# two-layer hybrid decoder step with feed-forward, windowed attention, retention, norms

A Trainium2 kernel in Tile, and a series of changes to it. Each change is traced through the code, then its result is given.

Each layer runs a feed-forward block, a mixer of windowed attention and retention, and a second feed-forward block over 304 token columns, 288 once the last layer's mixer raises `T0`, with x held in SBUF as eight feature blocks. Weights arrive on SP into four `raw` slots, ACT and DVE split them into `hi` and `lo` halves, and `mm3` forms each weight product with three matmuls into PSUM banks. `Post` keeps the first output half in `yg`, the second in its banks and the summed squares in `acc`; `step` then forms x scaled by s plus the gained output, and `unscale` later divides s out. Attention, retention and rotation work is queued in `A`, `R` and `later` and issued between matmuls. Tracked accesses supply the semaphores, a tile's slot is freed by its last accessor, and `tc.manual_schedule()` keeps the code's order on each engine.

## The inputs

The reference program's inputs, by name, type and shape:

~~~text
x_prompt: float32 [1, 256, 1024]
x_sample: float32 [1, 32, 1024]
cache_swa_k: float32 [2, 1, 128, 2, 64]
cache_swa_v: float32 [2, 1, 128, 2, 64]
state_ret: float32 [2, 1, 8, 64, 64]
meta_tokens: float32 [16, 1024]
w_in: float32 [2, 1024, 2816]
w_out: float32 [2, 1024, 1024]
attn_sinks: float32 [2, 8]
ffn1_w_in: float32 [2, 1024, 5632]
ffn1_w_out: float32 [2, 2816, 1024]
ffn2_w_in: float32 [2, 1024, 5632]
ffn2_w_out: float32 [2, 2816, 1024]
norm_ffn1_pre: float32 [2, 1024]
norm_ffn1_post: float32 [2, 1024]
norm_mix_pre: float32 [2, 1024]
norm_mix_post: float32 [2, 1024]
norm_ffn2_pre: float32 [2, 1024]
norm_ffn2_post: float32 [2, 1024]
final_norm: float32 [1024]
~~~

## The kernel

This version passes the check below. Parts that the changes do not touch are left out, as marked.

~~~python
from contextlib import ExitStack
import numpy as np
import concourse.bass as bass
import concourse.tile as tile
from concourse import mybir
from concourse._compat import with_exitstack
F32 = mybir.dt.float32
F32R = mybir.dt.float32r
ACTF = mybir.ActivationFunctionType
ALU = mybir.AluOpType
AXX = mybir.AxisListType.X
P = 128
DM = 1024
KD = DM // P
DEPTH = 2
NMETA = 16
SEQ = 256
DEC = 32
CH = 64
N = NMETA + SEQ + DEC
SA = NMETA + SEQ
DFF = 2816
KF = DFF // P
INW = 2816
H = 8
HD = 64
TEND = SEQ + CH
EPS = 1e-6
TT = ((0, 128), (128, 128), (256, 48))
C_RK, C_RQ, C_RV, C_Q, C_K, C_G = 1280, 768, 1792, 0, 512, 2304
WIN = {1: (0, 80), 2: (0, 144), 3: (16, 208), 4: (80, 272)}
VP = {"E": (0, 80), "F": (80, 144), "G": (16, 144), "I": (144, 272), "S": (272, 304)}
PIECES = {1: (("E", 80),), 2: (("E", 80), ("F", 64)), 3: (("G", 128), ("I", 64)), 4: (("F", 64), ("I", 128))}
BUFS = 10
AHEAD = 8
RAWS = 4
def shape_tables():
    pos = np.concatenate([np.arange(CH - NMETA, TEND), np.arange(DEC)]).astype(np.float64)
    f = 10000.0 ** (-np.arange(HD // 2, dtype=np.float64) / (HD // 2))
    fr = np.tile(f, 4)
# ... lines 41 to 70 left out
def tile_hybrid_step(ctx, tc, I, O):
    nc = tc.nc
    PE, ACT, DVE, POOL, SP = nc.tensor, nc.scalar, nc.vector, nc.gpsimd, nc.sync
    const = ctx.enter_context(tc.tile_pool(name="const", bufs=1))
    wp = ctx.enter_context(tc.tile_pool(name="wp", bufs=1))
    ap = ctx.enter_context(tc.tile_pool(name="ap", bufs=1))
    ps = ctx.enter_context(tc.tile_pool(name="ps", bufs=8, space=bass.MemoryType.PSUM))
    ctx.enter_context(tc.manual_schedule())
    def bank():
        return ps.tile([P, 512], F32, tag="bk", name="bk")
    chunks = []
    def ch_ffn_in(w):
        v = w.rearrange("(k p) (s c) -> p k s c", p=P, s=2)
        for g in range(KF // 2):
            for kk in range(KD // 2):
                chunks.append((v[:, 2 * kk:2 * kk + 2, :, g * 256:(g + 1) * 256], dict(k=2, s=2)))
    def ch_cols(w, c0, nk):
        v = w.rearrange("(k p) c -> p k c", p=P)
        for kk in range(nk // 2):
            chunks.append((v[:, 2 * kk:2 * kk + 2, c0:c0 + 512], dict(k=2)))
    def ch_pair(w, c0):
        v = w.rearrange("(k p) c -> p k c", p=P)
        for kk in range(KD // 4):
            chunks.append((v[:, 4 * kk:4 * kk + 4, c0:c0 + 256], dict(k=4)))
    def ch_qkv(w):
        v = w[:, 0:1024].rearrange("(k p) (s c) -> p k s c", p=P, s=2)
        for kk in range(KD // 2):
            chunks.append((v[:, 2 * kk:2 * kk + 2, :, 0:256], dict(k=2, s=2)))
    for l in range(DEPTH):
        ch_ffn_in(I["ffn1_w_in"][l])
        ch_cols(I["ffn1_w_out"][l], 0, KF)
        ch_cols(I["ffn1_w_out"][l], 512, KF)
        ch_qkv(I["w_in"][l])
        for c0 in (C_Q + 256, C_RK, C_RQ, C_RV, C_RK + 256, C_RQ + 256, C_RV + 256, C_G, C_G + 256):
            ch_pair(I["w_in"][l], c0)
        ch_cols(I["w_out"][l], 0, KD)
        ch_cols(I["w_out"][l], 512, KD)
        ch_ffn_in(I["ffn2_w_in"][l])
        ch_cols(I["ffn2_w_out"][l], 0, KF)
        ch_cols(I["ffn2_w_out"][l], 512, KF)
    raws, split = {}, {}
    st = {"dma": 0, "split": 0, "use": 0, "free": 0, "cap": 1 << 30, "ramp": 0}
    def load_to(c):
        while st["dma"] < min(c, len(chunks)):
            src, dims = chunks[st["dma"]]
            r = wp.tile([P, 1024], F32, tag="raw", bufs=RAWS, name="raw")
            if "s" in dims:
                v = r.rearrange("p (k s c) -> p k s c", **dims)
                for s in range(2):
                    SP.dma_start(out=v[:, :, s], in_=src[:, :, s])
            else:
                SP.dma_start(out=r.rearrange("p (k c) -> p k c", **dims), in_=src)
            raws[st["dma"]] = r
            st["dma"] += 1
    def split_one():
# ... lines 126 to 128 left out
        hi = wp.tile([P, 512], F32R, tag="hi", bufs=BUFS, name="hi")
        lo = wp.tile([P, 512], F32R, tag="lo", bufs=BUFS, name="lo")
        ACT.activation(out=hi, in_=r, func=ACTF.Copy)
        DVE.tensor_tensor(out=lo, in0=r, in1=hi.bitcast(F32), op=ALU.subtract)
        split[i] = (hi, lo)
# ... lines 134 to 137 left out
    def advance(most=2):
        while most and st["split"] < min(st["free"] + AHEAD, 2 * len(chunks)) and st["split"] < st["cap"]:
            split_one()
            most -= 1
    def piece():
        i = st["use"]
        st["use"] += 1
        while st["split"] <= i:
            split_one()
        return split.pop(i)
# ... lines 148 to 150 left out
    A, R = threads["a"], threads["r"]
# ... lines 152 to 159 left out
    def flush():
        while later:
            later.pop(0)[1]()
        while threads["a"] or threads["r"]:
            for q in threads.values():
                if q:
                    q.pop(0)[0]()
    def mm3(out, w, c, xh, xl, first, last):
        hi, lo = w
        a, b = hi[:, c * P:(c + 1) * P], lo[:, c * P:(c + 1) * P]
        PE.matmul(out=out, lhsT=a, rhs=xh, start=first, stop=False)
        PE.matmul(out=out, lhsT=b, rhs=xh, start=False, stop=False)
        PE.matmul(out=out, lhsT=a, rhs=xl, start=False, stop=last)
    def group4(nk, xh, xl, n, order, done):
        bk = [bank() for _ in range(4)]
        for k in range(nk - 2):
# ... lines 176 to 190 left out
    def group2(xh, xl, n, done):
        bk = [bank() for _ in range(2)]
        for k in range(6):
            if k % 2 == 0:
                w = piece()
            for m in range(2):
                mm3(bk[m][:, :n], w, (k % 2) * 2 + m, xh(k), xl(k), k == 0, False)
            st["free"] += k % 2
            tick(775)
        w = piece()
        for m in range(2):
            for k in range(6, 8):
                mm3(bk[m][:, :n], w, (k % 2) * 2 + m, xh(k), xl(k), False, k == 7)
            done(m, bk)
            st["free"] += m
            tick(775)
    def cload(name, shape, eng=ACT):
        t = const.tile(shape, F32, name="c_" + name)
        eng.dma_start(out=t, in_=I[name])
        return t
    ident = cload("ident", [P, P])
    x = ap.tile([P, KD, N], F32, tag="x", name="x")
    gcol = const.tile([P, 96], F32, name="gcol")
    ones = const.tile([P, P], F32, name="ones")
    DVE.memset(ones, 1.0)
    epst = const.tile([P, 1], F32, name="epst")
    DVE.memset(epst, EPS)
    with tc.tile_pool(name="xin", bufs=1, reuse_waits="tile") as xin:
        xtok = [xin.tile([P, DM], F32, name=f"xt{t}") for t in range(3)]
        gr = xin.tile([16, P], F32, name="gr")
# ... lines 221 to 228 left out
        for _ in range(12):
            PE.matmul(out=warm[:, 0:P], lhsT=ones, rhs=ones, start=True, stop=True)
        def x_in(hf):
            for t, (t0, tn) in enumerate(TT):
                b = bank()
# ... lines 234 to 247 left out
        x_in(1)
    def gain(i, l, k):
        c = 16 * i + 8 * l + k
        return gcol[:, c:c + 1]
    rot = const.tile([P, 2, N], F32, name="rot")
    kdec = const.tile([P, 4, H], F32, name="kdec")
    gqt = const.tile([P, 4, DEC], F32, name="gqt")
    fint = const.tile([P, 8], F32, name="fint")
    blk = const.tile([P, P], F32, name="blk")
    sinkp = const.tile([P, DEPTH, 4], F32, name="sinkp")
    sinks = const.tile([P, DEPTH, 2], F32, name="sinks")
    sinkm = const.tile([P, 2], F32, name="sinkm")
    nsinkp = const.tile([P, DEPTH, 4], F32, name="nsinkp")
    nsinks = const.tile([P, DEPTH, 2], F32, name="nsinks")
    nsinkm = const.tile([P, 2], F32, name="nsinkm")
    sk = I["attn_sinks"]
    def sink_ap(off, dims):
        return bass.AP(tensor=sk.tensor, offset=off, ap=dims)
    gr5 = const.tile([80, P], F32, name="gr5")
    def late_gains():
        gb = bank()
        PE.transpose(out=gb[:, 0:80], in_=gr5, identity=ident[0:80, 0:80])
        DVE.tensor_copy(gcol[:, 16:96], gb[:, 0:80])
        for i in (1, 5):
            DVE.tensor_scalar(out=gcol[:, 16 * i:16 * i + 16], in0=gcol[:, 16 * i:16 * i + 16], scalar1=0.5,
                              scalar2=None, op0=ALU.mult)
# ... lines 274 to 288 left out
    def new_act():
        return [ap.tile([P, 4, N], F32R, tag="act", bufs=4, name="act") for _ in range(4)]
    def act_hi(k, ua, pre):
        ACT.activation(out=ua[k // 4][:, k % 4, T0:], in_=x[:, k, T0:], func=ACTF.Copy, scale=gain(*pre, k))
    def act_lo(k, ua, pre):
        DVE.scalar_tensor_tensor(out=ua[2 + k // 4][:, k % 4, T0:], in0=x[:, k, T0:], scalar=gain(*pre, k),
                                 in1=ua[k // 4][:, k % 4, T0:].bitcast(F32), op0=ALU.mult, op1=ALU.subtract)
    def stat_sq(k, acc):
        sq = ap.tile([P, N], F32, tag="sq", bufs=2, name="sq")
        ACT.activation(out=sq[:, T0:], in_=x[:, k, T0:], func=ACTF.Square)
        if k == 0:
            POOL.tensor_copy(acc[:, T0:], sq[:, T0:])
        else:
            POOL.tensor_tensor(out=acc[:, T0:], in0=acc[:, T0:], in1=sq[:, T0:], op=ALU.add)
    def small(name, tag=None, bufs=1):
        return ap.tile([P, N], F32, tag=tag or name, bufs=bufs, name=name)
    def pre_norm(pre, prev):
# ... lines 306 to 308 left out
        for k in range(KD + 1):
# ... lines 310 to 313 left out
            if k:
                act_lo(k - 1, ua, pre)
                stat_sq(k - 1, acc)
            if prev is None:
                split_one()
        st["cap"] = st["use"] + 14
        def stats():
            b = bank()
            PE.matmul(out=b[:, T0:N], lhsT=ones, rhs=acc[:, T0:], start=True, stop=True)
            sd = small("sd")
            if prev is None:
                ACT.activation(out=sd[:, T0:], in_=b[:, T0:N], func=ACTF.Sqrt, scale=1.0 / DM, bias=epst)
            else:
                DVE.scalar_tensor_tensor(out=sd[:, T0:], in0=b[:, T0:N], scalar=1.0 / DM, in1=prev.se[:, T0:], op0=ALU.mult,
                                         op1=ALU.add)
                ACT.activation(out=sd[:, T0:], in_=sd[:, T0:], func=ACTF.Sqrt)
            DVE.reciprocal(out=rb[:, T0:], in_=sd[:, T0:])
            st["cap"] = 1 << 30
        return (lambda k: ua[k // 4][:, k % 4, T0:]), (lambda k: ua[2 + k // 4][:, k % 4, T0:]), rb, stats
    T0 = 0
    class Post:
        def __init__(self, post):
            self.post = post
            self.yg = ap.tile([P, 4, N], F32, tag="act", bufs=4, name="yg")
            self.acc = small("acc")
            self.b2 = None
            self.last = None
        def done0(self, m, bk):
            y = bk[m][:, :N - T0]
            sq = ap.tile([P, N], F32, tag="sq", bufs=2, name="sq")
            ACT.activation(out=sq[:, T0:], in_=y, func=ACTF.Square)
            DVE.tensor_scalar(out=self.yg[:, m, T0:], in0=y, scalar1=gain(*self.post, m), scalar2=None, op0=ALU.mult)
            if m == 0:
                POOL.tensor_copy(self.acc[:, T0:], sq[:, T0:])
            else:
                POOL.tensor_tensor(out=self.acc[:, T0:], in0=self.acc[:, T0:], in1=sq[:, T0:], op=ALU.add)
        def done1(self, m, bk):
            self.bk = bk
            y = bk[m][:, :N - T0]
            sq = ap.tile([P, N], F32, tag="sq", bufs=2, name="sq")
            ACT.activation(out=sq[:, T0:], in_=y, func=ACTF.Square)
            if m < 3:
                (DVE if m == 2 else POOL).tensor_tensor(out=self.acc[:, T0:], in0=self.acc[:, T0:], in1=sq[:, T0:], op=ALU.add)
            else:
                self.last = sq
        def finish(self):
            b = bank()
            PE.matmul(out=b[:, T0:N], lhsT=ones, rhs=self.acc[:, T0:], start=True, stop=False)
            PE.matmul(out=b[:, T0:N], lhsT=ones, rhs=self.last[:, T0:], start=False, stop=True)
            s = small("s")
            se = small("se")
            ACT.activation(out=s[:, T0:], in_=b[:, T0:N], func=ACTF.Sqrt, scale=1.0 / DM, bias=epst)
            self.s, self.se = s, se
        def step(self, k):
            if k == 0:
                for j in range(4, KD):
                    POOL.tensor_tensor(out=x[:, j, T0:], in0=x[:, j, T0:], in1=self.s[:, T0:], op=ALU.mult)
            if k < 4:
                DVE.tensor_tensor(out=x[:, k, T0:], in0=x[:, k, T0:], in1=self.s[:, T0:], op=ALU.mult)
            if k < 4:
                DVE.tensor_tensor(out=x[:, k, T0:], in0=x[:, k, T0:], in1=self.yg[:, k, T0:], op=ALU.add)
            else:
                DVE.scalar_tensor_tensor(out=x[:, k, T0:], in0=self.bk[k - 4][:, :N - T0], scalar=gain(*self.post, k),
                                         in1=x[:, k, T0:], op0=ALU.mult, op1=ALU.add)
            if k == KD - 1:
                ACT.activation(out=self.se[:, T0:], in_=self.s[:, T0:], func=ACTF.Square, scale=EPS ** 0.5)
        def unscale(self):
            rs = small("rs")
            DVE.reciprocal(out=rs[:, T0:], in_=self.s[:, T0:])
            for k in range(KD):
                POOL.tensor_tensor(out=x[:, k, T0:], in0=x[:, k, T0:], in1=rs[:, T0:], op=ALU.mult)
    def ffn(pre, post, prev, last=False):
        xh, xl, rb, stats = pre_norm(pre, prev)
        n = N - T0
        with tc.tile_pool(name="ffn", bufs=1, reuse_waits="tile") as fp:
            hh = [fp.tile([P, N], F32R, name=f"hh{j}") for j in range(KF)]
            hl = [fp.tile([P, N], F32R, name=f"hl{j}") for j in range(KF)]
# ... lines 391 to 393 left out
            def pair(g, j, bk):
                a = 2 * g + j
                tg = fp.tile([P, N], F32, tag="tg", bufs=2, name="tg")
                sg = fp.tile([P, N], F32, tag="sg", bufs=2, name="sg")
                tu = fp.tile([P, N], F32, tag="tu", bufs=2, name="tu")
# ... lines 399 to 401 left out
                DVE.tensor_tensor(out=tu[:, T0:], in0=tu[:, T0:], in1=sg[:, T0:], op=ALU.mult)
                ACT.activation(out=hh[a][:, T0:], in_=tu[:, T0:], func=ACTF.Copy)
                DVE.tensor_tensor(out=hl[a][:, T0:], in0=tu[:, T0:], in1=hh[a][:, T0:].bitcast(F32), op=ALU.subtract)
            def done(g):
                def f(m, bk):
                    if g and m >= 2:
                        pair(g, m - 2, bk)
                return f
# ... lines 410 to 427 left out
            if not last:
                group4(KF, hx, lx, n, range(4), p.done1)
                p.finish()
            else:
                fin.p = p
                later.append((clock[0] + 3000, fin.y_in))
                group4(KF, hx, lx, n, range(4), fin.done1)
                fin.finish()
        return p
    class Final:
        TN = 96
        def start(self, fp):
            self.fp = fp
            self.gf = fp.tile([P, DM], F32, name="gf")
            SP.dma_start(out=self.gf, in_=bass.AP(tensor=I["final_norm"].tensor, offset=0, ap=[[0, P], [1, DM]]))
            self.xt = fp.tile([P, 3, DM], F32, name="xtm")
            self.xg = fp.tile([P, 3, DM], F32, name="xgm")
            self.sq = fp.tile([P, DM], F32, name="sqm")
            self.sm = fp.tile([P, 5, 4], F32, name="smm")
            self.tb = {}
        def tok(self, t):
            return slice(NMETA + self.TN * t, NMETA + self.TN * t + self.TN)
        def x_in(self, t, hf):
            b = bank()
            for k in range(4):
                PE.transpose(out=b[0:self.TN, k * P:(k + 1) * P], in_=x[:, 4 * hf + k, self.tok(t)], identity=ident)
            ACT.activation(out=self.xt[0:self.TN, t, hf * 512:hf * 512 + 512], in_=b[0:self.TN], func=ACTF.Copy)
        def y_in(self):
            for t in range(3):
                self.tb[t, 0] = bank()
                for k in range(4):
                    PE.transpose(out=self.tb[t, 0][0:self.TN, k * P:(k + 1) * P], in_=self.p.yg[:, k, self.tok(t)],
                                 identity=ident)
            self.yg2 = ap.tile([P, 4, N], F32, tag="act", bufs=4, name="yg2")
        def tr(self, m):
            for t in range(3):
                if m == 0:
                    self.tb[t, 1] = bank()
                PE.transpose(out=self.tb[t, 1][0:self.TN, m * P:(m + 1) * P], in_=self.yg2[:, m, self.tok(t)], identity=ident)
        def done1(self, m, bk):
            y = bk[m][:, :N - T0]
            DVE.tensor_scalar(out=self.yg2[:, m, T0:], in0=y, scalar1=gain(*self.p.post, 4 + m), scalar2=None, op0=ALU.mult)
            self.p.done1(m, bk)
            if m:
                self.tr(m - 1)
        def finish(self):
            n, sm, p = self.TN, self.sm, self.p
            sb = bank()
            for i, a in enumerate((p.acc, p.last)):
                for t in range(3):
                    PE.matmul(out=sb[0:n, 4 * i + t:4 * i + t + 1], lhsT=a[:, self.tok(t)], rhs=ones[:, 0:1], start=True,
                              stop=True)
            self.tr(3)
            v, s, q, w, r2 = (sm[0:n, i, 0:3] for i in range(5))
            DVE.tensor_copy(s, sb[0:n, 0:3])
            DVE.tensor_tensor(out=v, in0=sb[0:n, 4:7], in1=s, op=ALU.add)
            ACT.activation(out=v, in_=v, func=ACTF.Sqrt, scale=1.0 / DM, bias=epst[0:n])
            DVE.reciprocal(out=v, in_=v)
            for t in range(3):
                for hf in range(2):
                    xs = self.xt[0:n, t, hf * 512:hf * 512 + 512]
                    DVE.scalar_tensor_tensor(out=xs, in0=self.tb[t, hf][0:n], scalar=v[:, t:t + 1], in1=xs, op0=ALU.mult,
                                             op1=ALU.add)
                xt, xg = self.xt[0:n, t], self.xg[0:n, t]
                ACT.activation(out=self.sq[0:n], in_=xt, func=ACTF.Square, accum_out=w[:, t:t + 1])
                ACT.activation(out=r2[:, t:t + 1], in_=w[:, t:t + 1], func=ACTF.Sqrt, scale=1.0 / DM, bias=epst[0:n])
                (POOL if t == 2 else DVE).tensor_tensor(out=xg, in0=xt, in1=self.gf[0:n], op=ALU.mult)
                DVE.reciprocal(out=r2[:, t:t + 1], in_=r2[:, t:t + 1])
                ACT.activation(out=xg, in_=xg, func=ACTF.Copy, scale=r2[:, t:t + 1])
                a = t * n
                if a + n <= SEQ:
                    SP.dma_start(out=O["y_prompt"][0, a:a + n], in_=xg)
                else:
                    SP.dma_start(out=O["y_prompt"][0, a:SEQ], in_=xg[0:SEQ - a])
                    SP.dma_start(out=O["y_sample"][0], in_=xg[SEQ - a:n])
    fin = Final()
    def mixer(l, prev):
        nonlocal T0
        lastl = l == DEPTH - 1
        xh, xl, rb, stats = pre_norm((2, l), prev)
        with tc.tile_pool(name="mix", bufs=1, reuse_waits="tile") as mp:
            def tl(name, shape, dt=F32, tag=None, bufs=1):
                return mp.tile(shape, dt, tag=tag or name, bufs=bufs, name=name)
            dec = tl("dec", [P, H, 320])
            SP.dma_start(out=dec, in_=I["dec"])
            ck = tl("ck", [P, 2, 2, HD])
            for d in range(2):
                SP.dma_start(out=ck[:, :, d], in_=I["cache_swa_k"][l, 0])
            cv = tl("cv", [P, 2, HD])
            SP.dma_start(out=cv, in_=I["cache_swa_v"][l, 0])
            s0 = tl("s0", [P, 4, HD])
            SP.dma_start(out=s0, in_=I["state_ret"][l, 0].rearrange("(q two) d e -> (two d) q e", two=2))
            qr = tl("qr", [P, 4, 2, N])
            qb = tl("qb", [P, 2, 2, 4, 2, CH])
            qs = tl("qs", [P, 2, 2, 2, DEC])
            POOL.memset(qr, 0.0)
            POOL.memset(qb, 0.0)
            POOL.memset(qs, 0.0)
            qm = None
            if not lastl:
                qm = tl("qm", [P, 2, 2, 2, NMETA])
                POOL.memset(qm, 0.0)
            at = [tl(f"at{i}", [P, 496]) for i in range(3)]
            for a in at:
                POOL.memset(a[:, SA:N], 0.0)
            kr = tl("kr", [P, 4, N])
            vt = tl("vt", [P, 3, 4 * P])
            qg = tl("qg", [P, 4, 2, DEC])
# ... lines 536 to 544 left out
            def rot_tables():
                POOL.tensor_tensor(out=cr, in0=rot, in1=rb.rearrange("p (o t) -> p o t", o=1).to_broadcast([P, 2, N]),
                                  op=ALU.mult)
            def rotate(bk, i, dst):
                t1 = tl("t1", [P, 2, N], bufs=2)
                t2 = tl("t2", [P, 2, N], bufs=1)
                t3 = tl("t3", [P, 2, N], bufs=1)
                for m in range(2):
                    y = bk[m][:, :N]
                    DVE.tensor_tensor(out=t2[:, m], in0=y, in1=cr[:, 1], op=ALU.mult)
                    DVE.tensor_tensor(out=t1[:, m], in0=y, in1=cr[:, 0], op=ALU.mult)
                for q in range(4):
                    o = q ^ 1
                    SP.dma_start(out=t3[32 * q:32 * q + 32], in_=t2[32 * o:32 * o + 32])
                def add():
                    if dst is kr:
                        DVE.tensor_tensor(out=kr[:, 2 * i:2 * i + 2], in0=t1, in1=t3, op=ALU.add)
                    else:
                        for par in range(2):
                            s = slice(64 * par, 64 * par + 64)
                            DVE.tensor_tensor(out=qr[s, 2 * i:2 * i + 2, par], in0=t1[s], in1=t3[s], op=ALU.add)
                return add
            held = {}
            def done_rot(i, dst):
                def f(m, bk):
                    if m == 1:
                        later.append((clock[0] + 3100, rotate(bk, i, dst)))
                return f
            def k_state(p):
                c = {}
                def tr():
                    b = bank()
                    for t, o in enumerate((0, P, N - P)):
                        PE.transpose(out=b[:, t * P:(t + 1) * P], in_=kr[:, p, o:o + P], identity=ident)
                    k2 = tl("k2", [P, 4, P])
                    c["k2"] = k2
                    v4 = lambda a: a.rearrange("p t (h d) -> p t h d", h=2)
                    src = b[:, 0:3 * P].rearrange("p (t c) -> p t c", t=3)
                    def kx(i0, i1):
                        return kdec[:, i0:i1, 2 * p:2 * p + 2].rearrange("p t (h o) -> p t h o", o=1).to_broadcast(
                            [P, i1 - i0, 2, HD])
                    DVE.tensor_tensor(out=v4(k2[:, 0:3]), in0=v4(src), in1=kx(0, 3), op=ALU.mult)
                    DVE.tensor_tensor(out=v4(k2[:, 3:4]), in0=v4(src[:, 2:3]), in1=kx(3, 4), op=ALU.mult)
                def mm():
                    b = bank()
                    k2 = c["k2"]
                    for t in range(3):
                        PE.matmul(out=b[:, 0:P], lhsT=k2[:, t], rhs=vt[:, t, p * P:(p + 1) * P], start=t == 0, stop=t == 2)
                    PE.matmul(out=b[:, P:2 * P], lhsT=k2[:, 3], rhs=vt[:, 2, p * P:(p + 1) * P], start=True, stop=True)
                    for par in range(2):
                        s = slice(64 * par, 64 * par + 64)
                        DVE.tensor_copy(stt[s, 0, p], b[s, 64 * par:64 * par + 64])
                        DVE.scalar_tensor_tensor(out=stt[s, 1, p], in0=s0[s, p], scalar=fint[s, 4 + p:5 + p],
# ... lines 598 to 613 left out
            def done_rv(i):
                def f(m, bk):
                    zr = tl("zr", [P, N], bufs=2)
                    p = 2 * i + m
                    DVE.tensor_tensor(out=zr, in0=bk[m][:, :N], in1=rb, op=ALU.mult)
                    def tr():
                        b = bank()
                        for t, o in enumerate((0, P, N - P)):
                            PE.transpose(out=b[:, t * P:(t + 1) * P], in_=zr[:, o:o + P], identity=ident)
                        ACT.activation(out=vt[:, :, p * P:(p + 1) * P],
                                       in_=b[:, 0:3 * P].rearrange("p (t c) -> p t c", t=3), func=ACTF.Copy)
                    R.append((tr, clock[0] + 3000))
                    if m == 1:
                        queue_ret(i)
                return f
# ... lines 629 to 654 left out
                def g():
                    pr = slice(2 * i, 2 * i + 2)
                    DVE.tensor_tensor(out=qg[:, pr], in0=qr[:, pr, :, SA:N],
                                      in1=gqt[:, pr].rearrange("p q (o t) -> p q o t", o=1).to_broadcast([P, 2, 2, DEC]),
                                      op=ALU.mult)
                    ret_scores(4 * i)
# ... lines 661 to 674 left out
            def norm_sq(p):
                nsq[p] = ap.tile([P, N], F32, tag="sq", bufs=2, name="sq")
                ACT.activation(out=nsq[p], in_=osb[:, p], func=ACTF.Square)
            def norm(p):
                o, sq = osb[:, p], nsq.pop(p)
                b = bank()
                PE.matmul(out=b[:, 0:N], lhsT=blk, rhs=sq, start=True, stop=True)
                sd = tl("gsd", [P, N], bufs=2)
                ACT.activation(out=sd, in_=b[:, 0:N], func=ACTF.Sqrt, scale=1.0 / HD, bias=epst)
                DVE.reciprocal(out=sd, in_=sd)
                POOL.tensor_tensor(out=o, in0=o, in1=sd, op=ALU.mult)
            def done_kv(m, bk):
# ... lines 687 to 695 left out
                    def tr():
                        b = bank()
                        PE.transpose(out=b[:, 0:P], in_=zk[:, 144:272], identity=ident)
                        PE.transpose(out=b[0:DEC, P:2 * P], in_=zk[:, SA:N], identity=ident)
                        for g in range(2):
                            PE.transpose(out=b[:, (2 + g) * P:(3 + g) * P], in_=ck[:, g].rearrange("p a d -> p (a d)"),
                                         identity=ident)
                        kt = tl("kt", [P, 2, P])
                        ACT.activation(out=kt[:, 0], in_=b[:, 0:P], func=ACTF.Copy)
                        ACT.activation(out=kt[0:DEC, 1], in_=b[0:DEC, P:2 * P], func=ACTF.Copy)
                        ACT.activation(out=kc, in_=b[:, 2 * P:4 * P].rearrange("p (g c) -> p g c", g=2), func=ACTF.Copy)
                        POOL.dma_start(out=O["prompt_swa_k"][l, 0].rearrange("t g d -> t (g d)"), in_=kt[:, 0])
                        POOL.dma_start(out=O["sample_swa_k"][l, 0, P - DEC:P].rearrange("t g d -> t (g d)"), in_=kt[0:DEC, 1])
                    A.append((tr, clock[0] + 4600))
                else:
                    zv = tl("zv", [P, N])
                    DVE.tensor_tensor(out=zv, in0=bk[1][:, :N], in1=rb, op=ALU.mult)
                    def tr():
                        b = bank()
                        b2 = bank()
                        dsts = [(b if i < 4 else b2)[0:e - a, (i % 4) * P:(i % 4 + 1) * P]
                                for i, (a, e) in enumerate(VP.values())]
                        for (a, e), dst in zip(VP.values(), dsts):
                            PE.transpose(out=dst, in_=zv[:, a:e], identity=ident)
                        for i, (nm, dst) in enumerate(zip(VP, dsts)):
                            a, e = VP[nm]
                            ACT.activation(out=vpc[nm][0:e - a], in_=dst, func=ACTF.Copy)
                        POOL.dma_start(out=O["prompt_swa_v"][l, 0].rearrange("t g d -> t (g d)"), in_=vpc["I"])
                        POOL.dma_start(out=O["sample_swa_v"][l, 0, P - DEC:P].rearrange("t g d -> t (g d)"), in_=vpc["S"][0:DEC])
                    A.append((tr, clock[0] + 5400))
            def done_q(g):
                def f(m, bk):
                    y = bk[m]
                    for par in range(2):
                        s = slice(64 * par, 64 * par + 64)
                        DVE.tensor_tensor(out=qb[s, g, m, :, par], in0=y[s, NMETA:SA].rearrange("p (c t) -> p c t", c=4),
                                          in1=rb[s, NMETA:SA].rearrange("p (c t) -> p c t", c=4), op=ALU.mult)
                        DVE.tensor_tensor(out=qs[s, g, par, m], in0=y[s, SA:N], in1=rb[s, SA:N], op=ALU.mult)
                        if qm is not None:
                            DVE.tensor_tensor(out=qm[s, g, par, m], in0=y[s, 0:NMETA], in1=rb[s, 0:NMETA], op=ALU.mult)
                    if m == 1:
                        queue_attn(g)
                return f
            def softmax(S, rows, nk, nb, sink, nsink):
                pt = tl("pt", [P, 2, 192], bufs=3)
                sm = tl("sm", [P, 8, 2], bufs=4)
                r = slice(0, rows)
                mx, nm, es, dn, rd = (sm[r, i, 0:nb] for i in range(5))
                DVE.tensor_reduce(out=mx, in_=S, axis=AXX, op=ALU.max)
                DVE.scalar_tensor_tensor(out=nm, in0=mx, scalar=-0.125, in1=nsink, op0=ALU.mult, op1=ALU.min)
                DVE.tensor_tensor(out=es, in0=nm, in1=sink, op=ALU.add)
                for j in range(nb):
                    ACT.activation(out=pt[r, j, 0:nk], in_=S[:, j], func=ACTF.Exp, scale=0.125, bias=nm[:, j:j + 1],
                                   accum_out=dn[:, j:j + 1])
                ACT.activation(out=es, in_=es, func=ACTF.Exp)
                def norm():
                    DVE.tensor_tensor(out=dn, in0=dn, in1=es, op=ALU.add)
                    DVE.reciprocal(out=rd, in_=dn)
                    for j in range(nb):
                        DVE.tensor_scalar(out=pt[r, j, 0:nk], in0=pt[r, j, 0:nk], scalar1=rd[:, j:j + 1], scalar2=None,
                                          op0=ALU.mult)
                return pt, norm
            def attn_unit(g, c, obk):
                k0, k1 = WIN[c]
                nk = k1 - k0
                e = {}
                def scores():
                    b = bank()
                    v = b.rearrange("p (j n) -> p j n", j=2)
                    for j in range(2):
                        PE.matmul(out=v[:, j, 0:nk], lhsT=qb[:, g, j, c - 1].rearrange("p a t -> p (a t)"), rhs=kd[:, g, k0:k1],
                                  start=True, stop=True)
                    e["pt"], e["norm"] = softmax(v[:, :, 0:nk], P, nk, 2, sinkP[:, 2 * g:2 * g + 2], ia[0][:, 2 * g:2 * g + 2])
                def trans():
                    b = bank()
                    pT = tl("pT", [P, 2, 2, P], bufs=2)
                    o = 0
                    for i, (nm, n) in enumerate(PIECES[c]):
                        for j in range(2):
                            PE.transpose(out=b[0:n, (2 * i + j) * P:(2 * i + j + 1) * P], in_=e["pt"][:, j, o:o + n],
                                         identity=ident)
                        o += n
                    for i, (nm, n) in enumerate(PIECES[c]):
                        src = b[0:n, 2 * i * P:(2 * i + 2) * P].rearrange("p (j t) -> p j t", j=2)
                        if i:
                            DVE.tensor_copy(pT[0:n, i], src)
                        else:
                            ACT.activation(out=pT[0:n, i], in_=src, func=ACTF.Copy)
                    e["pT"] = pT
                def pv():
                    if c == 1:
                        obk.append(bank())
                    ob = obk[0].rearrange("p (j t) -> p j t", j=2)
                    np_ = len(PIECES[c])
                    for i, (nm, n) in enumerate(PIECES[c]):
                        for par in range(2):
                            PE.matmul(out=ob[64 * par:64 * par + 64, :, (c - 1) * CH:c * CH],
                                      lhsT=vpc[nm][0:n, g * HD:g * HD + HD],
                                      rhs=e["pT"][0:n, i, :, 64 * par:64 * par + 64], start=i == 0, stop=i == np_ - 1)
                    if c == 4:
                        dh, dl = mh[0][:, 2 * g:2 * g + 2, NMETA:SA], ml[0][:, 2 * g:2 * g + 2, NMETA:SA]
                        ACT.activation(out=dh, in_=ob, func=ACTF.Copy)
                        DVE.tensor_tensor(out=dl, in0=ob, in1=dh.bitcast(F32), op=ALU.subtract)
                return scores, trans, pv, lambda: e["norm"]()
            def side_unit(q, n, t0, sink, nsink, meta):
                e = {}
                rows = 4 * n
                nk = NMETA if meta else P + DEC
                def scores():
                    b = bank()
                    v = b.rearrange("p (g n) -> p g n", g=2)
                    for g in range(2):
                        w = q[:, g].rearrange("p a b t -> p (a b t)")
                        if meta:
                            PE.matmul(out=v[0:rows, g, 0:nk], lhsT=w, rhs=kd[:, g, 0:NMETA], start=True, stop=True)
                        else:
                            PE.matmul(out=v[0:rows, g, 0:P], lhsT=w, rhs=kc[:, g], start=True, stop=True)
                            PE.matmul(out=v[0:rows, g, P:nk], lhsT=w, rhs=kd[:, g, SA:N], start=True, stop=True)
                    e["pt"], e["norm"] = softmax(v[0:rows, :, 0:nk], rows, nk, 2, sink, nsink)
                def trans():
                    b = bank()
                    pT = tl("pT", [P, 2, 2, P], bufs=2)
                    pcs = ((0, NMETA),) if meta else ((0, P), (P, DEC))
                    for i, (o, m) in enumerate(pcs):
                        for g in range(2):
                            PE.transpose(out=b[0:m, (2 * i + g) * P:(2 * i + g) * P + rows], in_=e["pt"][0:rows, g, o:o + m],
                                         identity=ident[0:rows, 0:rows])
                    for i, (o, m) in enumerate(pcs):
                        DVE.tensor_copy(pT[0:m, i, :, 0:rows],
                                        b[0:m, 2 * i * P:(2 * i + 2) * P].rearrange("p (g t) -> p g t", g=2)[:, :, 0:rows])
                    e["pT"], e["pcs"] = pT, pcs
                def pv():
                    ob = bank()[:, 0:4 * n].rearrange("p (j t) -> p j t", j=4)
                    pcs = e["pcs"]
                    for g in range(2):
                        for par in range(2):
                            for i, (o, m) in enumerate(pcs):
                                src = vpc["E"] if meta else (cv.rearrange("p g d -> p (g d)") if i == 0 else vpc["S"])
                                PE.matmul(out=ob[64 * par:64 * par + 64, 2 * g:2 * g + 2],
                                          lhsT=src[0:m, g * HD:g * HD + HD],
                                          rhs=e["pT"][0:m, i, g, 2 * n * par:2 * n * par + 2 * n], start=i == 0,
                                          stop=i == len(pcs) - 1)
                    dh, dl = mh[0][:, :, t0:t0 + n], ml[0][:, :, t0:t0 + n]
                    ACT.activation(out=dh, in_=ob, func=ACTF.Copy)
                    DVE.tensor_tensor(out=dl, in0=ob, in1=dh.bitcast(F32), op=ALU.subtract)
                return scores, trans, pv, lambda: e["norm"]()
            def queue_attn(g):
                obk = []
                us = [attn_unit(g, c, obk) for c in (1, 2, 3, 4)]
                if g == 1:
                    us.append(side_unit(qs, DEC, SA, sinkS, ia[1], False))
                    if qm is not None:
                        us.append(side_unit(qm, NMETA, 0, sinkm[0:64], nsinkm[0:64], True))
                n = len(us)
                t = clock[0] + (3000 if g else 11000)
                for i in range(n + 3):
                    if i < n:
                        A.append((lambda i=i: (us[i][0](), us[i - 1][3]() if i else None), t))
                    elif i == n:
                        us[n - 1][3]() if False else A.append((us[n - 1][3], t))
                    if 2 <= i < n + 2:
                        A.append((us[i - 2][1], t))
                    if i >= 3:
                        A.append((us[i - 3][2], t))
            zgs = []
            def done_g(i):
                def f(m, bk):
                    if m == 0:
                        zgs.append(tl("zg", [P, 2, N], tag="t1", bufs=2))
                    DVE.tensor_tensor(out=zgs[i][:, m, T0:], in0=bk[m][:, :N - T0], in1=rb[:, T0:], op=ALU.mult)
                return f
            def gate_out():
                mh[1] = ap.tile([P, 4, N], F32R, tag="act", bufs=4, name="act")
                ml[1] = ap.tile([P, 4, N], F32R, tag="act", bufs=4, name="act")
                for p in range(4):
                    zg, o = zgs[p // 2][:, p % 2, T0:], osb[:, p, T0:]
                    ACT.activation(out=zg, in_=zg, func=ACTF.Silu)
                    DVE.tensor_tensor(out=o, in0=o, in1=zg, op=ALU.mult)
                    ACT.activation(out=mh[1][:, p, T0:], in_=o, func=ACTF.Copy)
                    DVE.tensor_tensor(out=ml[1][:, p, T0:], in0=o, in1=mh[1][:, p, T0:].bitcast(F32), op=ALU.subtract)
            first = group4(KD, xh, xl, N, (2, 3, 0, 1), lambda m, bk: None)
            stats()
            done_kv(0, first[2:])
            done_kv(1, first[2:])
            ACT.preload_act_table(ACTF.Exp)
            advance(2)
            for m in range(2):
                done_q(0)(m, first)
            rot_tables()
            group2(xh, xl, N, done_q(1))
            for i in range(2):
                group2(xh, xl, N, done_rot(i, kr))
                if i == 0:
                    prev.unscale()
                group2(xh, xl, N, done_rot(i, qr))
                group2(xh, xl, N, done_rv(i))
            if lastl:
                T0 = NMETA
            n = N - T0
            group2(xh, xl, n, done_g(0))
            group2(xh, xl, n, done_g(1))
            flush()
            gate_out()
            p = Post((3, l))
            ox, lx = (lambda k: mh[k // 4][:, k % 4, T0:]), (lambda k: ml[k // 4][:, k % 4, T0:])
            group4(KD, ox, lx, n, range(4), p.done0)
            ACT.preload_act_table(ACTF.Sqrt)
            group4(KD, ox, lx, n, range(4), p.done1)
            p.finish()
        return p
# ... lines 906 to 910 left out
_INS = ["x_prompt", "x_sample", "cache_swa_k", "cache_swa_v", "state_ret", "meta_tokens", "w_in", "w_out", "attn_sinks",
        "ffn1_w_in", "ffn1_w_out", "ffn2_w_in", "ffn2_w_out", "norm_ffn1_pre", "norm_ffn1_post", "norm_mix_pre",
        "norm_mix_post", "norm_ffn2_pre", "norm_ffn2_post", "final_norm"]
_OUTS = [("y_prompt", (1, 256, 1024)), ("y_sample", (1, 32, 1024)), ("prompt_swa_k", (2, 1, 128, 2, 64)),
         ("prompt_swa_v", (2, 1, 128, 2, 64)), ("prompt_ret", (2, 1, 8, 64, 64)), ("sample_swa_k", (2, 1, 128, 2, 64)),
         ("sample_swa_v", (2, 1, 128, 2, 64)), ("sample_ret", (2, 1, 8, 64, 64))]
def kernel(**inputs):
# ... lines 918 to 924 left out
    for name, a in given.items():
        arrays[f"in_{name}_dram"] = a
        I[name] = nc.dram_tensor(f"in_{name}_dram", a.shape, mybir.dt.from_np(a.dtype), kind="ExternalInput").ap()
    for i, (name, shape) in enumerate(_OUTS):
        O[name] = nc.dram_tensor(f"out_{i}_dram", shape, F32, kind="ExternalOutput").ap()
# ... lines 930 to 934 left out
~~~

## The check

Each version is built for the chip and then run in the instruction-level simulator with its race detector on. The run must end, and the outputs must be finite and agree with the reference within bounds. A version can fail by a data race (a PSUM bank conflict among them), a semaphore race, a deadlock, NaN or inf, wrong values, a read of memory that it has not written, or a refusal by the build. The simulator fills memory that was never written with NaN and refuses most reads of bytes that still belong to an earlier tile. Tile gives a tile its slot at its first write; tiles of one tag take their slots in the order in which the code first writes them, while other ready work may be reordered; a deadlock over slots is found when the kernel is built.

## Change 1, to the kernel above

~~~diff
--- before.py
+++ after.py
@@ -353,7 +353,7 @@
             sq = ap.tile([P, N], F32, tag="sq", bufs=2, name="sq")
             ACT.activation(out=sq[:, T0:], in_=y, func=ACTF.Square)
             if m < 3:
-                (DVE if m == 2 else POOL).tensor_tensor(out=self.acc[:, T0:], in0=self.acc[:, T0:], in1=sq[:, T0:], op=ALU.add)
+                DVE.tensor_tensor(out=self.acc[:, T0:], in0=self.acc[:, T0:], in1=sq[:, T0:], op=ALU.add)
             else:
                 self.last = sq
         def finish(self):
@@ -499,7 +499,7 @@
                     SP.dma_start(out=O["y_prompt"][0, a:a + n], in_=xg)
                 else:
                     SP.dma_start(out=O["y_prompt"][0, a:SEQ], in_=xg[0:SEQ - a])
-                    SP.dma_start(out=O["y_sample"][0], in_=xg[SEQ - a:n])
+                    ACT.dma_start(out=O["y_sample"][0], in_=xg[SEQ - a:n])
     fin = Final()
     def mixer(l, prev):
         nonlocal T0
@@ -558,11 +558,11 @@
                     SP.dma_start(out=t3[32 * q:32 * q + 32], in_=t2[32 * o:32 * o + 32])
                 def add():
                     if dst is kr:
-                        DVE.tensor_tensor(out=kr[:, 2 * i:2 * i + 2], in0=t1, in1=t3, op=ALU.add)
+                        POOL.tensor_tensor(out=kr[:, 2 * i:2 * i + 2], in0=t1, in1=t3, op=ALU.add)
                     else:
                         for par in range(2):
                             s = slice(64 * par, 64 * par + 64)
-                            DVE.tensor_tensor(out=qr[s, 2 * i:2 * i + 2, par], in0=t1[s], in1=t3[s], op=ALU.add)
+                            POOL.tensor_tensor(out=qr[s, 2 * i:2 * i + 2, par], in0=t1[s], in1=t3[s], op=ALU.add)
                 return add
             held = {}
             def done_rot(i, dst):
@@ -751,9 +751,8 @@
                 def norm():
                     DVE.tensor_tensor(out=dn, in0=dn, in1=es, op=ALU.add)
                     DVE.reciprocal(out=rd, in_=dn)
-                    for j in range(nb):
-                        DVE.tensor_scalar(out=pt[r, j, 0:nk], in0=pt[r, j, 0:nk], scalar1=rd[:, j:j + 1], scalar2=None,
-                                          op0=ALU.mult)
+                    ACT.activation(out=pt[r, 0, 0:nk], in_=pt[r, 0, 0:nk], func=ACTF.Copy, scale=rd[:, 0:1])
+                    DVE.tensor_scalar(out=pt[r, 1, 0:nk], in0=pt[r, 1, 0:nk], scalar1=rd[:, 1:2], scalar2=None, op0=ALU.mult)
                 return pt, norm
             def attn_unit(g, c, obk):
                 k0, k1 = WIN[c]
@@ -847,7 +846,7 @@
                     if qm is not None:
                         us.append(side_unit(qm, NMETA, 0, sinkm[0:64], nsinkm[0:64], True))
                 n = len(us)
-                t = clock[0] + (3000 if g else 11000)
+                t = clock[0] + (3000 if g else 13000)
                 for i in range(n + 3):
                     if i < n:
                         A.append((lambda i=i: (us[i][0](), us[i - 1][3]() if i else None), t))
@@ -885,7 +884,7 @@
             group2(xh, xl, N, done_q(1))
             for i in range(2):
                 group2(xh, xl, N, done_rot(i, kr))
-                if i == 0:
+                if i == 1:
                     prev.unscale()
                 group2(xh, xl, N, done_rot(i, qr))
                 group2(xh, xl, N, done_rv(i))
~~~

The change moves rotation adds from DVE to POOL, done1's squares sum to DVE, half of softmax's norm and the y_sample store to ACT, delays the first attention queue, and calls unscale one iteration later. Two things are to be checked: whether unscale still divides all of x before T0 moves and the next step reads x, and whether every t1 and t3 slot is released before rotate writes it again.

`prev.s` is a one-slot tile, `small("s")`, and the next tile of that tag is first written in the mixer's own `p.finish()`, the last call of the mixer. `unscale` takes the reciprocal of s on DVE, and POOL then multiplies `x[:, k, T0:]` for all eight k. The call stands in trip i == 1, while `T0 = NMETA` stands after that loop, so T0 is 0 and all 304 columns are covered. The mixer returns p after `p.finish()`, so the next `step` on x follows both.

Each `rotate` takes one of two t1 slots and the only t3 slot, and `add` is the last reader of both. It enters `later` at `clock[0] + 3100`, and from one rotate to the next `group2` makes at least eight `tick(775)` calls, 6200, so each add is issued before the next rotate. The third add stands on POOL behind the products of `unscale`. These need x and rs, and the reciprocal for rs is issued ahead of the fourth rotate. Every wait points back in the code, so each slot comes free.

Verdict: it passes the check.

Result: the version passed the check.

## Change 2, on top of change 1

~~~diff
--- before.py
+++ after.py
@@ -488,12 +488,19 @@
                     xs = self.xt[0:n, t, hf * 512:hf * 512 + 512]
                     DVE.scalar_tensor_tensor(out=xs, in0=self.tb[t, hf][0:n], scalar=v[:, t:t + 1], in1=xs, op0=ALU.mult,
                                              op1=ALU.add)
-                xt, xg = self.xt[0:n, t], self.xg[0:n, t]
+                xt = self.xt[0:n, t]
                 ACT.activation(out=self.sq[0:n], in_=xt, func=ACTF.Square, accum_out=w[:, t:t + 1])
                 ACT.activation(out=r2[:, t:t + 1], in_=w[:, t:t + 1], func=ACTF.Sqrt, scale=1.0 / DM, bias=epst[0:n])
-                (POOL if t == 2 else DVE).tensor_tensor(out=xg, in0=xt, in1=self.gf[0:n], op=ALU.mult)
+                if t == 1:
+                    POOL.tensor_tensor(out=self.xg[0:n, t], in0=xt, in1=self.gf[0:n], op=ALU.mult)
+            for t in range(3):
+                xt, xg = self.xt[0:n, t], self.xg[0:n, t]
                 DVE.reciprocal(out=r2[:, t:t + 1], in_=r2[:, t:t + 1])
-                ACT.activation(out=xg, in_=xg, func=ACTF.Copy, scale=r2[:, t:t + 1])
+                if t == 1:
+                    ACT.activation(out=xg, in_=xg, func=ACTF.Copy, scale=r2[:, t:t + 1])
+                else:
+                    DVE.scalar_tensor_tensor(out=xg, in0=xt, scalar=r2[:, t:t + 1], in1=self.gf[0:n], op0=ALU.mult,
+                                             op1=ALU.mult)
                 a = t * n
                 if a + n <= SEQ:
                     SP.dma_start(out=O["y_prompt"][0, a:a + n], in_=xg)
@@ -884,7 +891,7 @@
             group2(xh, xl, N, done_q(1))
             for i in range(2):
                 group2(xh, xl, N, done_rot(i, kr))
-                if i == 1:
+                if i == 0:
                     prev.unscale()
                 group2(xh, xl, N, done_rot(i, qr))
                 group2(xh, xl, N, done_rv(i))
~~~

The change splits Final.finish's token loop in two, forms xg on POOL then ACT for t == 1 and by one fused DVE operation otherwise, and calls unscale in iteration 0. Two things are to be checked: whether each xg and r2 column is completely written before its reader in the second loop, and whether prev.s still holds its value and x is unread between the step and unscale.

In the first loop ACT writes `w[:, t:t + 1]` through `accum_out` and then `r2[:, t:t + 1]`; for t == 1 POOL writes `self.xg[0:n, t]`. In the second loop DVE inverts column t of r2 in place. For t == 1 ACT scales xg by it. For t == 0 and t == 2 one DVE operation forms xt times r2 times gf over the same 96 rows and 1024 columns, and xt was finished by both `hf` additions of the first loop. The stores follow: t == 2 starts at a = 192, so 64 rows go to y_prompt and 32 to y_sample. Each reader has a tracked writer ahead of it that covers its whole range.

The tag of `s` has one slot, next refilled by the mixer's `p.finish()`, long after trip i == 0. `pre_norm` reads the scaled x on purpose: `stats` adds `prev.se`, which is EPS times s squared, so the 1 / s in rb cancels the s in x. The groups then read ua tiles, and the next `step` belongs to the p returned after `p.finish()`. Unscaling in trip i == 0 lies between these two.

Verdict: it passes the check.

Result: the version passed the check.

## Change 3, on top of change 2

~~~diff
--- before.py
+++ after.py
@@ -98,16 +98,16 @@
             chunks.append((v[:, 2 * kk:2 * kk + 2, :, 0:256], dict(k=2, s=2)))
     for l in range(DEPTH):
         ch_ffn_in(I["ffn1_w_in"][l])
+        ch_cols(I["ffn1_w_out"][l], 512, KF)
         ch_cols(I["ffn1_w_out"][l], 0, KF)
-        ch_cols(I["ffn1_w_out"][l], 512, KF)
         ch_qkv(I["w_in"][l])
         for c0 in (C_Q + 256, C_RK, C_RQ, C_RV, C_RK + 256, C_RQ + 256, C_RV + 256, C_G, C_G + 256):
             ch_pair(I["w_in"][l], c0)
+        ch_cols(I["w_out"][l], 512, KD)
         ch_cols(I["w_out"][l], 0, KD)
-        ch_cols(I["w_out"][l], 512, KD)
         ch_ffn_in(I["ffn2_w_in"][l])
+        ch_cols(I["ffn2_w_out"][l], 512, KF)
         ch_cols(I["ffn2_w_out"][l], 0, KF)
-        ch_cols(I["ffn2_w_out"][l], 512, KF)
     raws, split = {}, {}
     st = {"dma": 0, "split": 0, "use": 0, "free": 0, "cap": 1 << 30, "ramp": 0}
     def load_to(c):
@@ -342,7 +342,7 @@
             y = bk[m][:, :N - T0]
             sq = ap.tile([P, N], F32, tag="sq", bufs=2, name="sq")
             ACT.activation(out=sq[:, T0:], in_=y, func=ACTF.Square)
-            DVE.tensor_scalar(out=self.yg[:, m, T0:], in0=y, scalar1=gain(*self.post, m), scalar2=None, op0=ALU.mult)
+            DVE.tensor_scalar(out=self.yg[:, m, T0:], in0=y, scalar1=gain(*self.post, 4 + m), scalar2=None, op0=ALU.mult)
             if m == 0:
                 POOL.tensor_copy(self.acc[:, T0:], sq[:, T0:])
             else:
@@ -370,11 +370,10 @@
                     POOL.tensor_tensor(out=x[:, j, T0:], in0=x[:, j, T0:], in1=self.s[:, T0:], op=ALU.mult)
             if k < 4:
                 DVE.tensor_tensor(out=x[:, k, T0:], in0=x[:, k, T0:], in1=self.s[:, T0:], op=ALU.mult)
-            if k < 4:
-                DVE.tensor_tensor(out=x[:, k, T0:], in0=x[:, k, T0:], in1=self.yg[:, k, T0:], op=ALU.add)
+                DVE.scalar_tensor_tensor(out=x[:, k, T0:], in0=self.bk[k][:, :N - T0], scalar=gain(*self.post, k),
+                                         in1=x[:, k, T0:], op0=ALU.mult, op1=ALU.add)
             else:
-                DVE.scalar_tensor_tensor(out=x[:, k, T0:], in0=self.bk[k - 4][:, :N - T0], scalar=gain(*self.post, k),
-                                         in1=x[:, k, T0:], op0=ALU.mult, op1=ALU.add)
+                DVE.tensor_tensor(out=x[:, k, T0:], in0=x[:, k, T0:], in1=self.yg[:, k - 4, T0:], op=ALU.add)
             if k == KD - 1:
                 ACT.activation(out=self.se[:, T0:], in_=self.s[:, T0:], func=ACTF.Square, scale=EPS ** 0.5)
         def unscale(self):
@@ -454,19 +453,19 @@
             ACT.activation(out=self.xt[0:self.TN, t, hf * 512:hf * 512 + 512], in_=b[0:self.TN], func=ACTF.Copy)
         def y_in(self):
             for t in range(3):
-                self.tb[t, 0] = bank()
+                self.tb[t, 1] = bank()
                 for k in range(4):
-                    PE.transpose(out=self.tb[t, 0][0:self.TN, k * P:(k + 1) * P], in_=self.p.yg[:, k, self.tok(t)],
+                    PE.transpose(out=self.tb[t, 1][0:self.TN, k * P:(k + 1) * P], in_=self.p.yg[:, k, self.tok(t)],
                                  identity=ident)
             self.yg2 = ap.tile([P, 4, N], F32, tag="act", bufs=4, name="yg2")
         def tr(self, m):
             for t in range(3):
                 if m == 0:
-                    self.tb[t, 1] = bank()
-                PE.transpose(out=self.tb[t, 1][0:self.TN, m * P:(m + 1) * P], in_=self.yg2[:, m, self.tok(t)], identity=ident)
+                    self.tb[t, 0] = bank()
+                PE.transpose(out=self.tb[t, 0][0:self.TN, m * P:(m + 1) * P], in_=self.yg2[:, m, self.tok(t)], identity=ident)
         def done1(self, m, bk):
             y = bk[m][:, :N - T0]
-            DVE.tensor_scalar(out=self.yg2[:, m, T0:], in0=y, scalar1=gain(*self.p.post, 4 + m), scalar2=None, op0=ALU.mult)
+            DVE.tensor_scalar(out=self.yg2[:, m, T0:], in0=y, scalar1=gain(*self.p.post, m), scalar2=None, op0=ALU.mult)
             self.p.done1(m, bk)
             if m:
                 self.tr(m - 1)
@@ -484,7 +483,7 @@
             ACT.activation(out=v, in_=v, func=ACTF.Sqrt, scale=1.0 / DM, bias=epst[0:n])
             DVE.reciprocal(out=v, in_=v)
             for t in range(3):
-                for hf in range(2):
+                for hf in (1, 0):
                     xs = self.xt[0:n, t, hf * 512:hf * 512 + 512]
                     DVE.scalar_tensor_tensor(out=xs, in0=self.tb[t, hf][0:n], scalar=v[:, t:t + 1], in1=xs, op0=ALU.mult,
                                              op1=ALU.add)
@@ -891,7 +890,7 @@
             group2(xh, xl, N, done_q(1))
             for i in range(2):
                 group2(xh, xl, N, done_rot(i, kr))
-                if i == 0:
+                if i == 1:
                     prev.unscale()
                 group2(xh, xl, N, done_rot(i, qr))
                 group2(xh, xl, N, done_rv(i))
~~~

The change computes the upper 512 output columns first, so yg holds x rows 4 to 7 and bk rows 0 to 3, and calls unscale in iteration 1. Two things are to be checked: whether every gain, bk, yg and tb index follows the swapped halves, and whether yg gives up its "act" slot before pre_norm's last act tile is first written, given that step reads yg through k == 7.

`ch_cols(..., 512, ...)` now precedes the column-0 call, so the `done0` group holds output blocks 4 to 7. `done0` uses `gain(*self.post, 4 + m)`, `step` takes `self.bk[k]` with gain k below 4 and `self.yg[:, k - 4, T0:]` above, `y_in` fills `tb[t, 1]`, `Final.done1` uses gain m, `tr` fills `tb[t, 0]`, and `finish` walks `(1, 0)`. The indices agree.

Tag "act" has four slots, and `yg` holds one. `act_hi` and `act_lo` for k below 4 take ua[0] and ua[2]; `act_hi` for k == 4 takes ua[1], which `act_lo` for k == 4 reads. Those three stay held for the groups that read xh and xl, so all four slots are taken. In trip k == 5, `act_lo(k - 1, ua, pre)` first writes ua[3] and waits on DVE for yg's slot. That slot frees only after `step` reads yg at k == 6 and k == 7, on DVE in later trips. Under `tc.manual_schedule()` these stand behind the waiting instruction, and the Trainium skill's page "PSUM — Partial Sum Buffer" calls VectorE's queue strict FIFO. The circle closes; the weight splits behind it on DVE keep the `raw` slots held too.

Verdict: it deadlocks.

Result: the version deadlocked.

~~~text
DeadlockException: Deadlock detected!
Tile act_2915 (needed by I-2954, InstTensorScalarPtr from kernel.py::294) is waiting for a slot of tag 'act' (without tag= or offset=, a tile's tag is its name) of pool 'ap' (bufs=4); all of that tag's slots are held by act_2912, act_2913, act_2914, yg_2115.
Tile raw_3052 (needed by I-3053, InstDMACopy from kernel.py::122) is waiting for a slot of tag 'raw' (without tag= or offset=, a tile's tag is its name) of pool 'wp' (bufs=4); all of that tag's slots are held by raw_2790, raw_2824, raw_2858, raw_2903.
If the tiles on a line above must be live at the same time, raise bufs= for their tag or give some of them another tag.
  line 935, in kernel: with _tile.TileContext(nc) as tc:
~~~

## Change 4, on top of change 2

~~~diff
--- before.py
+++ after.py
@@ -506,7 +506,7 @@
                     SP.dma_start(out=O["y_prompt"][0, a:a + n], in_=xg)
                 else:
                     SP.dma_start(out=O["y_prompt"][0, a:SEQ], in_=xg[0:SEQ - a])
-                    ACT.dma_start(out=O["y_sample"][0], in_=xg[SEQ - a:n])
+                    SP.dma_start(out=O["y_sample"][0], in_=xg[SEQ - a:n])
     fin = Final()
     def mixer(l, prev):
         nonlocal T0
@@ -565,7 +565,7 @@
                     SP.dma_start(out=t3[32 * q:32 * q + 32], in_=t2[32 * o:32 * o + 32])
                 def add():
                     if dst is kr:
-                        POOL.tensor_tensor(out=kr[:, 2 * i:2 * i + 2], in0=t1, in1=t3, op=ALU.add)
+                        DVE.tensor_tensor(out=kr[:, 2 * i:2 * i + 2], in0=t1, in1=t3, op=ALU.add)
                     else:
                         for par in range(2):
                             s = slice(64 * par, 64 * par + 64)
@@ -891,7 +891,7 @@
             group2(xh, xl, N, done_q(1))
             for i in range(2):
                 group2(xh, xl, N, done_rot(i, kr))
-                if i == 0:
+                if i == 1:
                     prev.unscale()
                 group2(xh, xl, N, done_rot(i, qr))
                 group2(xh, xl, N, done_rv(i))
~~~

The change issues the y_sample store from SP, adds the kr rotation on DVE while qr stays on POOL, and calls prev.unscale in iteration 1. Two things are to be checked: whether t1 and t3 are released by adds on alternating engines before rotate writes them again, and whether unscale finishes x over all columns before T0 changes and the mixer's Post steps it.

The rotates run in the order kr, qr, kr, qr, with two t1 slots and one t3 slot. The kr adds are on DVE and the qr adds on POOL, each due 3100 after its rotate, and `group2` makes at least eight `tick(775)` calls, 6200, before the next one. The second kr rotate takes the t1 freed by the first kr add, which stands earlier on DVE, and its t3 copies wait for the first qr add, issued on POOL before `unscale`. The second qr rotate takes the t1 freed by that same POOL add and the t3 freed by the second kr add on DVE. The two `zg` tiles of tag "t1" follow the last two adds. Each wait reaches back to work already issued, so both tags keep moving.

`unscale` in trip i == 1 multiplies all eight blocks of `x[:, k, T0:]` on POOL. `T0 = NMETA` stands after the loop, so the slice starts at column 0 and spans 304 columns. `self.s` keeps its one slot until the mixer's `p.finish()`, and the p that later steps x is returned after that call. x is complete first.

Verdict: it passes the check.

Result: the version passed the check.
